# A change to a kernel

A Trainium2 kernel in raw Bass. Each change is traced through the code before it is run; then its result is given, and at the end why.

## The inputs

From the reference program:

~~~python
D_MODEL = 1024
BATCH = 1
SEQ = 512
DEPTH = 1
CHUNK = 64
EPS = 1e-6
NEG_INF = -1e30
ATT_HEADS = 8
ATT_HEAD_DIM = 64
ATT_WIDTH = ATT_HEADS * ATT_HEAD_DIM
LEFT_CHUNKS = 8
BAND_CHUNKS = LEFT_CHUNKS + 1
BAND = BAND_CHUNKS * CHUNK
REL_MAX = 128
REL_BUCKETS = (CHUNK - 1) + REL_MAX + 1
SSM_WIDTH = D_MODEL - ATT_WIDTH
SSM_GROUP = 16
SSM_GROUPS = SSM_WIDTH // SSM_GROUP
SSM_STATE = 64
MIX_WIDTH = ATT_WIDTH + SSM_WIDTH
IN_WIDTH = 3 * ATT_WIDTH + SSM_WIDTH
MEM_LEN = 256
MEM_HEADS = 4
MEM_HEAD_DIM = D_MODEL // MEM_HEADS
PEER_HEADS = 8
PEER_KEYS = 128
PEER_EXPERTS = PEER_KEYS * PEER_KEYS
PEER_TOPK = 16
PEER_QDIM = 256
PEER_BLOCK = 128
DEPTH_2 = 2
SSD_HEAD_DIM = 64
SSD_INNER = D_MODEL
SSD_HEADS = SSD_INNER // SSD_HEAD_DIM
SSD_GROUPS = 2
SSD_STATE = 128
SSD_CONV = 4
SSD_CHUNK = 128
SSD_XBC = SSD_INNER + 2 * SSD_GROUPS * SSD_STATE
MLA_HEADS = D_MODEL // 128
MLA_NOPE = 128
MLA_ROPE = 64
MLA_V = 128
MLA_Q_LORA = D_MODEL // 2
MLA_QBLOCK = 128
def setup_inputs(seed=0):
    out = dict(first_inputs(seed))
    for name, value in second_inputs(seed + 1).items():
        if name != "x":
            out[name + "_2"] = value
    return out
def setup_inputs(seed=0):
    import zlib
    import numpy as np
    out = dict(_drawn_inputs(seed))
    spreads = {}
    factors = {'att_q_g': 2.762,
     'ssm_lam_re': 33.251,
     'ssm_b_glu': 6.856,
     'norm_mem_g': 8.0,
     'norm_memkv_g': 7.022,
     'mem_q_g': 8.0,
     'mem_k_g': 8.0,
     'norm1_g_2': 3.117,
     'ssd_conv_b_2': 8.0,
     'ssd_d_2': 64.0,
     'ssd_norm_g_2': 23.997,
     'mla_q_norm_g_2': 8.0,
     'mla_kv_norm_g_2': 8.0,
     'gdn_norm_g_2': 8.0,
     'norm2_g_2': 2.867,
     'final_norm_g_2': 7.945}
    for name, (base, spread) in spreads.items():
        noise = np.random.default_rng([zlib.crc32(name.encode()), seed]).standard_normal(out[name].shape)
        drawn = base * np.exp(spread * noise) if base else spread * noise
        out[name] = jnp.asarray(drawn.astype(out[name].dtype))
    for name, factor in factors.items():
        out[name] = (out[name] * factor).astype(out[name].dtype)
    return out
~~~

## The kernel

This version passes the check below. Parts that the changes do not touch are left out, as marked.

~~~python
import math
from contextlib import ExitStack, contextmanager
import concourse.bass as bass
from concourse import mybir
F32 = mybir.dt.float32
F32R = mybir.dt.float32r
I32 = mybir.dt.int32
U32 = mybir.dt.uint32
ALU = mybir.AluOpType
ACT = mybir.ActivationFunctionType
AX = mybir.AxisListType
P = 128
T = 512
TT = T // P
D = 1024
DC = D // P
EPS = 1e-6
NEG = -1e30
SLOTS = 4
# ... lines 20 to 25 left out
ROOMS = (160, 160 + ROOM)
class Rooms:
    def __init__(self):
        self.turn, self.left = 0, None
    def enter(self, n):
        assert n <= ROOM
        first = ROOMS[self.turn % 2]
        self.turn += 1
        before, self.left = self.left, range(first, first + n)
        return self.left, before
ROOMS_NOW = [Rooms()]
@contextmanager
def stage(nc, names):
    names = names.split()
    numbers, before = ROOMS_NOW[0].enter(len(names))
# ... lines 41 to 49 left out
class Chain:
    def __init__(self, eng, sem):
        self.eng, self.sem, self.n = eng, sem, 0
# ... lines 53 to 69 left out
class Norm:
    NAMES = "squared_act squared_dve summed rooted inverse spread scaled high low"
    def __init__(self, nc, x, y, chunks, group, tools, width, gain, scratch, banks, pair=None, mean=True, parts=1):
        self.nc, self.x, self.chunks, self.group, self.width, self.gain = nc, x, chunks, group, width, gain
        self.scratch, self.banks, self.pair, self.mean, self.parts = scratch, banks, pair, mean, parts
        buffer, self.eps, self.ident, columns, _ = tools
        self.columns = columns[:, 0:1] if parts == 1 else columns[:, 1:3]
        self.y = scratch if pair else y
        self.groups = chunks // group
        self.tiles = x(0).shape[-1] // P
        n = self.groups * self.tiles * parts
        self.sums, self.root = banks[4][:, 0:n], buffer[:, 0:n]
# ... lines 82 to 91 left out
        nc.scalar.activation(self.root, self.sums, ACT.Sqrt, scale=1.0 / self.width if self.mean else 1.0, bias=self.eps)\
# ... lines 93 to 141 left out
    def beside(self, at, pace=1, source=None):
        self.at, self.pace, self.source = at, pace, source
        return self
    def step(self, i):
# ... lines 146 to 194 left out
class GroupNorm:
    NAMES = "squared added spread rooted inverse scaled high low"
    def __init__(self, nc, x, y, chunks, group, tools, width, gain, scratch, banks, at, pace=1, source=None, pair=None, ones=None):
        self.nc, self.x, self.y, self.chunks, self.group, self.width, self.gain = nc, x, y, chunks, group, width, gain
        self.scratch, self.banks, self.at, self.pace, self.source, self.pair = scratch, banks, at, pace, source, pair
        self.eps, self.ones = tools[1], tools[4] if ones is None else ones
        self.n = x(0).shape[-1]
    def take(self, sems):
        (self.squared, self.added, self.spread, self.rooted, self.inverse, self.scaled, self.high, self.low) = sems
# ... lines 204 to 248 left out
    def pool(self, pool):
        for c in range(self.chunks if self.pair else 0):
            pool.wait_ge(self.high, c + 1)
            self.nc.gpsimd.tensor_tensor(self.pair[1](c), self.y(c), self.pair[0](c).bitcast(F32), ALU.subtract).then_inc(self.low, 1)
class Split:
    NAMES = "high low"
    def __init__(self, nc, x, chunks, pair):
        self.nc, self.x, self.chunks, self.pair = nc, x, chunks, pair
    def take(self, sems):
        self.high, self.low = sems
    def act(self, act):
        for c in range(self.chunks):
            self.nc.scalar.copy(self.pair[0](c), self.x(c)).then_inc(self.high, 1)
    def pe(self, pe):
        pass
    def dve(self, dve):
        for c in range(self.chunks):
            dve.wait_ge(self.high, c + 1)
            self.nc.vector.tensor_tensor(self.pair[1](c), self.x(c), self.pair[0](c).bitcast(F32), ALU.subtract)\
                .then_inc(self.low, 1)
# ... lines 269 to 280 left out
class Weights:
    def __init__(self, nc, held, ring):
        def sem(name):
            return held.enter_context(nc.semaphore(name))
        self.nc, self.ring = nc, ring
        self.wH = held.enter_context(nc.sbuf_tensor("weight_high", [P, HIGHS, D], F32R))
        self.wL = held.enter_context(nc.sbuf_tensor("weight_low", [P, LOWS, D], F32R))
        self.loaded = [sem(f"weight{u}_loaded") for u in range(SLOTS)]
        self.high_made, self.used = sem("weight_high_made"), sem("weight_used")
        self.low_made = [sem(f"weight_low{u}_made") for u in range(LOWS)]
        self.loads = self.highs = self.lows = self.placed = 0
    def load(self, sp, w, at, kc):
        g, self.loads = self.loads, self.loads + 1
        if g >= SLOTS:
            self.wait_low(sp, g - SLOTS)
        sp.dma_start(self.ring[:, g % SLOTS, 0:kc * P], row(w, at)).then_inc(self.loaded[g % SLOTS], 16)
# ... lines 297 to 304 left out
    def split_low(self, eng, ops, kc, at=None):
# ... lines 306 to 311 left out
        ops.tensor_tensor(self.wL[:, g % LOWS, 0:kc * P], self.ring[:, g % SLOTS, 0:kc * P],
                          self.wH[:, g % HIGHS, 0:kc * P].bitcast(F32), ALU.subtract).then_inc(self.low_made[g % LOWS], 1)
# ... lines 314 to 320 left out
class Ahead:
    def __init__(self, weights, w, at, kc=DC):
        self.weights, self.w, self.at, self.kc = weights, w, at, kc
# ... lines 324 to 329 left out
    def low(self, eng, ops):
        for _ in range(2):
            self.weights.split_low(eng, ops, self.kc)
class Fold:
    NAMES = "high low squared added summed rooted inverse"
    def __init__(self, nc, x, chunks, gain, pair, rstd, tools, spare, bank):
        self.nc, self.x, self.chunks, self.gain, self.pair, self.rstd, self.bank = nc, x, chunks, gain, pair, rstd, bank
        _, self.eps, _, _, self.ones = tools
        self.n = x(0).shape[-1]
        self.squares = lambda c: spare[:, c % 2, 0:self.n]
    def take(self, sems):
        self.high, self.low, self.squared, self.added, self.summed, self.rooted, self.inverse = sems
    def act_split(self, act):
        for c in range(self.chunks):
            self.nc.scalar.activation(self.pair[0](c), self.x(c), ACT.Identity, scale=self.gain(c)).then_inc(self.high, 1)
    def dve_split(self, dve):
        for c in range(self.chunks):
            dve.wait_ge(self.high, c + 1)
            self.nc.vector.scalar_tensor_tensor(self.pair[1](c), self.x(c), self.gain(c), self.pair[0](c).bitcast(F32), ALU.mult,
                                                ALU.subtract).then_inc(self.low, 1)
# ... lines 350 to 355 left out
    def dve_add(self, dve):
        for c in range(1, self.chunks):
# ... lines 358 to 360 left out
            self.nc.vector.tensor_tensor(self.rstd, self.rstd, self.squares(c), ALU.add).then_inc(self.added, 1)
    def pe_sum(self, pe):
        pe.wait_ge(self.added, self.chunks - 1)
        self.nc.tensor.matmul(self.bank[:, 0:self.n], self.ones, self.rstd, start=True, stop=True).then_inc(self.summed, 1)
# ... lines 365 to 372 left out
class Normalised:
    NAMES = "scaled high low"
    def __init__(self, nc, fold, pair, room):
        self.nc, self.fold, self.pair, self.room, self.chunks = nc, fold, pair, room, fold.chunks
    def take(self, sems):
        self.scaled, self.high, self.low = sems
    def act(self, act, c):
        act.wait_ge(self.scaled, c + 1)
        self.nc.scalar.copy(self.pair[0](c), self.room(c)).then_inc(self.high, 1)
    def dve(self, dve, c):
        if c < self.chunks:
            self.nc.vector.scalar_tensor_tensor(self.room(c), self.fold.x(c), self.fold.gain(c), self.fold.rstd, ALU.mult, ALU.mult)\
                .then_inc(self.scaled, 1)
        if c > 0:
            dve.wait_ge(self.high, c)
            self.nc.vector.tensor_tensor(self.pair[1](c - 1), self.room(c - 1), self.pair[0](c - 1).bitcast(F32), ALU.subtract)\
                .then_inc(self.low, 1)
class Linear:
    def __init__(self, name, w, at, tiles, kc, x, steps, n=T, behind=None, fed=None, lag=False):
        self.fed, self.lag = fed, lag
        self.name, self.w, self.at, self.tiles, self.kc, self.x, self.steps, self.n, self.behind = \
            name, w, at, tiles, kc, x, steps, n, behind
def linears(nc, name, specs, weights, banks, pre=None, fold=None, fold_late=None, beside=None, spill=None, fill=None, ahead=None,
            norms=(), loads=None, begin=None):
# ... lines 397 to 399 left out
    with stage(nc, " ".join(pre_names + step_names + [f"{name}_moved"])) as (block, *sems):
# ... lines 401 to 405 left out
        tiles = []
# ... lines 407 to 413 left out
        def run_steps(eng, which, i, only=None):
# ... lines 415 to 435 left out
        def _(eng):
            for n, sp in enumerate(specs):
                if fill and n == 2:
                    eng.wait_ge(norms[0].low, norms[0].chunks)
# ... lines 440 to 499 left out
        def _(eng):
            if pre:
                pre.pe(eng)
            for i, (sp, f) in enumerate(tiles):
                maker = next((x for x in specs if x.name == sp.behind), None)
                weights.wait_low(eng, base + i)
                if i >= SLOTS:
                    before, b = tiles[i - SLOTS]
                    eng.wait_ge(before.bank_read, b + 1)
                for c in range(sp.kc):
                    if maker and f == 0:
                        eng.wait_ge(maker.done[-1], c + 1)
                    if sp.fed and f == 0:
                        eng.wait_ge(sp.fed.low, c + 1)
# ... lines 514 to 523 left out
        def _(eng):
# ... lines 525 to 535 left out
            if pre:
                eng.wait_ge(pre.low, pre.chunks)
# ... lines 538 to 555 left out
def part(t, f):
# ... lines 557 to 559 left out
def chunks_of(t, base=0, n=T):
    return lambda c: t[:, base + c, 0:n]
def rmsnorm(nc, name, x, y, chunks, group, tools, width, gain, scratch, banks, mean=True, parts=1, ahead=None):
    alone(nc, name, Norm(nc, x, y, chunks, group, tools, width, gain, scratch, banks, mean=mean, parts=parts), ahead)
def turn(nc, name, src, dst, chunks, tiles, banks, ident):
    with stage(nc, f"{name}_turned {name}_copied") as (block, turned, copied):
        @block.tensor
        def _(pe):
            for c in range(chunks):
                if c >= 4:
                    pe.wait_ge(copied, c - 3)
                for t in range(tiles):
                    last = nc.tensor.transpose(banks[c % 4][:, t * P:(t + 1) * P], src(c)[:, t * P:(t + 1) * P], ident)
                last.then_inc(turned, 1)
        @block.scalar
        def _(act):
            for c in range(chunks):
                act.wait_ge(turned, c + 1)
                nc.scalar.copy(dst[:, :, c * P:(c + 1) * P], banks[c % 4][:, 0:tiles * P].rearrange("p (t n) -> p t n", n=P))\
                    .then_inc(copied, 1)
class GateBeside:
    NAMES = "gate_scaled"
    def __init__(self, nc, weights, w, at, x, rstd, dst, bank, ahead):
        self.nc, self.weights, self.w, self.at, self.x, self.rstd, self.dst, self.bank, self.ahead = \
            nc, weights, w, at, x, rstd, dst, bank, ahead
        self.base = weights.placed
        weights.placed += DC
    def take(self, sems):
        self.scaled, = sems
# ... lines 589 to 593 left out
    def pe(self, pe, j):
        f, quarter = divmod(j, 4)
        if quarter == 0:
            self.weights.wait_low(pe, self.base + f)
            if f:
                pe.wait_ge(self.scaled, f)
# ... lines 600 to 604 left out
    def evict(self, dve, f):
        dve.wait_ge(self.weights.used, self.base + f + 1)
        self.nc.vector.tensor_tensor(self.dst(f), self.bank, self.rstd, ALU.mult).then_inc(self.scaled, 1)
# ... lines 608 to 625 left out
def attention(nc, name, heads, scores, keys, scale, bias, values, depth, place, out, banks, sc, pr, pt, stats, ident,
              aside=None, beside=None, packed=False, in_banks=False):
    jobs = [(h, q) for h in range(heads) for q in range(TT)]
    with stage(nc, f"{name}_scored {name}_masked {name}_max {name}_exp {name}_inv {name}_probs {name}_turned "
# ... lines 630 to 644 left out
        def _(pe):
            def turn(j):
                h, q = jobs[j]
                pe.wait_ge(normed, j + 1)
                if j >= 2:
                    pe.wait_ge(copied, j - 1)
                for k in range(keys(q)):
                    last = nc.tensor.transpose(banks[2 + j % 2][:, k * P:(k + 1) * P], pr[:, j % 3, k * P:(k + 1) * P], ident)
                last.then_inc(turned, 1)
# ... lines 654 to 682 left out
        def _(dve):
# ... lines 684 to 692 left out
            for j, (h, q) in enumerate(jobs):
# ... lines 694 to 698 left out
                if b is None:
                    nc.vector.tensor_scalar(sc[:, j % 2, 0:w], score_banks[j % 3][:, 0:w], scale, None, ALU.mult).then_inc(masked, 1)
# ... lines 701 to 755 left out
def double_angle(nc, link, s, c, tmp, times=3):
# ... lines 757 to 762 left out
def bc(ap, n):
    return ap.unsqueeze(2).to_broadcast([ap.shape[0], ap.shape[1], n])
HEADS1, HD1 = 8, 64
SSM_TILES = 16
# ... lines 767 to 771 left out
def first_block(nc, dram, psum, hT, scratch, ring, weights, rstd, tools, spare, ident, iota):
    banks = [psum[:, b, :] for b in range(8)]
    with ExitStack() as held:
        vec = held.enter_context(nc.sbuf_tensor("vec1", [P, whole(VEC1_N)], F32))[:, 0:VEC1_N]
        both = held.enter_context(ExitStack())
        def col(name, k=0):
            return vec[:, VEC1[name][0] + k:VEC1[name][0] + k + 1]
        def cols(name):
            return vec[:, VEC1[name][0]:VEC1[name][0] + VEC1[name][1]]
        def norm_to(high, low, gain):
            return Norm(nc, chunks_of(hT), None, DC, DC, tools, D, lambda c: col(gain, c), chunks_of(scratch), banks,
                        pair=(chunks_of(high), chunks_of(low)))
        def folded(x, gain, pair, rstd):
            return Fold(nc, x, DC, lambda c: col(gain, c), pair, rstd, tools, spare, banks[7])
        def scaled_to(dst, rstd, n=T):
            return [("dve", True, lambda f, ps, s: nc.vector.tensor_tensor(dst[:, f, 0:n], ps, rstd, ALU.mult))]
        qkT = both.enter_context(nc.sbuf_tensor("qkT", [P, 8, T], F32))
        def tokens(t):
            return t.rearrange("p a (k n) -> p (a k) n", n=MEM)
        mkT, memT = tokens(qkT[:, 0:4, :]), tokens(qkT[:, 4:8, :])
        def mix():
            with ExitStack() as phase:
# ... lines 794 to 800 stand in the diff
                        sp.dma_start(hT[:].rearrange("p c n -> p (c n)"), dram["xT"]).then_inc(loaded, 16)
                        sp.dma_start(vec, dram["vec1"]).then_inc(loaded, 16)
                        ahead = Ahead(weights, dram["w_in"], 0)
                        ahead.sp(sp)
                        sp.wait_ge(loaded, 32)
                    @block.vector
                    def _(dve):
                        for k in range(2):
# ... lines 809 to 819 stand in the diff
                    qk = Linear("mix_qk", dram["w_in"], 0, 8, DC, x, scaled_to(qkT, rstd), fed=fold)
                    norm_qk = GroupNorm(nc, chunks_of(qkT), chunks_of(qkT), 8, 1, tools, HD1, lambda c: col("att_q_g" if c < 4 else "att_k_g"),
                                        chunks_of(scratch), banks, 2, source=qk, ones=halves)
                    linears(nc, "mix_in", [qk, Linear("mix_v", dram["w_in"], 8, 4, DC, x, scaled_to(vT, rstd)),
                                           Linear("mix_u", dram["w_in"], 12, 4, DC, x, scaled_to(uT, rstd))],
                            weights, banks, fold=fold, norms=[norm_qk, ssm], loads=ssm.loads)
                    turn(nc, "mix_v", chunks_of(vT), vS, 4, TT, banks, ident)
                with tables:
                    ssm.turns(tables, scratch)
                    def half(h):
                        return slice(64 * (h % 2), 64 * (h % 2) + 64)
                    attention(nc, "band", HEADS1,
                              lambda h, q: [(qkT[half(h), h // 2, q * P:(q + 1) * P], qkT[half(h), 4 + h // 2, 0:(q + 1) * P])],
                              lambda q: q + 1, HD1 ** -0.5, lambda h, q: ssm.bias[:, h, 384 - 128 * q:512],
                              lambda h, k: vS[:, k, h * HD1:(h + 1) * HD1], HD1, half,
                              lambda h: mixT[half(h), h // 2, :], banks, *attention_memory(scratch, ring, spare), ident,
                              aside=ssm, in_banks=True)
                    state_space(nc, dram, ssm, col, uT, vS, banks, scratch, ring, hT)
                gated_unit(nc, dram, cols, uT, mixT, vS, banks, scratch, Ahead(weights, dram["w_mem_k"], 0), memT)
                with ExitStack() as out:
                    yH = out.enter_context(nc.sbuf_tensor("mixed_high", [P, DC, T], F32R))
                    yL = out.enter_context(nc.sbuf_tensor("mixed_low", [P, DC, T], F32R))
# ... lines 842 to 854 left out
        def memory():
            with ExitStack() as phase:
# ... lines 857 to 859 left out
                with ExitStack() as projection:
                    mvT = projection.enter_context(nc.sbuf_tensor("mvT", [P, 8, MEM], F32))
                    xH = projection.enter_context(nc.sbuf_tensor("mem_x_high", [P, DC, T], F32R))
                    xL = projection.enter_context(nc.sbuf_tensor("mem_x_low", [P, DC, T], F32R))
# ... lines 864 to 876 left out
                with ExitStack() as turning:
                    turned_probs = turning.enter_context(nc.sbuf_tensor("turned_probs", [P, SLOTS, 8 * P], F32))
                    attention(nc, "memory", 8,
                          lambda h, q: [(mqT[:, 2 * (h // 2) + c, q * P:(q + 1) * P], mkT[:, 2 * (h // 2) + c, :]) for c in range(2)],
                          lambda q: 2, 256 ** -0.5, lambda h, q: None,
                          lambda h, k: mv[:, k, h * P:(h + 1) * P], P, lambda h: slice(0, P),
                          lambda h: moT[:, h, :], banks, *attention_memory(scratch, turned_probs, spare), ident)
                with ExitStack() as out:
                    yH = out.enter_context(nc.sbuf_tensor("mem_y_high", [P, DC, T], F32R))
                    yL = out.enter_context(nc.sbuf_tensor("mem_y_low", [P, DC, T], F32R))
                    pair = (chunks_of(yH), chunks_of(yL))
                    pre = Split(nc, chunks_of(moT), DC, pair)
                    linears(nc, "mem_out", [Linear("mem_o", dram["w_mem_o"], 0, 8, DC, pair, add_steps(nc, hT), fed=pre)], weights,
                            banks, pre=pre, ahead=Ahead(weights, dram["w_peer_q"], 0))
        mix()
        memory()
        both.close()
# ... lines 894 to 900 stand in the diff
        self.nc, self.dram, self.cols = nc, dram, cols
        self.par = sb("ssm_par", [P, 13, N])
        self.mag = self.par[:, 2, :]
        self.turns_int = sb("turns_int", [P, N], I32)
        self.power = sb("power", [P, 9, 2, N])
        self.cre, self.cim, self.c1, self.c2 = (mixT[:, 4 + k, :].rearrange("p (n w) -> p n w", w=32) for k in range(4))
# ... lines 907 to 915 stand in the diff
    def loads(self, sp):
        for dst, name in ((self.cre, "c_re"), (self.cim, "c_im")):
            sp.dma_start(dst.rearrange("p a b -> p (a b)"), self.dram[name]).then_inc(self.loaded, 16)
        sp.dma_start(self.bre[:].rearrange("p a b -> p (a b)"), self.dram["b_re"]).then_inc(self.loaded, 16)
        sp.dma_start(self.bim[:].rearrange("p a b -> p (a b)"), self.dram["b_im"]).then_inc(self.loaded, 16)
        sp.wait_ge(self.fold.low, self.fold.chunks)
        sp.wait_ge(self.fold.added, self.fold.chunks - 1)
        sp.dma_start(self.bias[:].rearrange("p h n -> p (h n)"), self.dram["bias"]).then_inc(self.bias_loaded, 16)
    def act_at(self, act, i):
        step, lre, mag, sn, cs = (self.par[:, k, :] for k in range(5))
        if i == 1:
            self.nc.scalar.activation(step, self.cols("log_step"), ACT.Exp).then_inc(self.step_done, 1)
        if i == 3:
            act.wait_ge(self.angles, 2)
            self.nc.scalar.activation(mag, lre, ACT.Exp).then_inc(self.exps, 1)
# ... lines 931 to 934 left out
    def dve_at(self, dve, i):
        nc, cols = self.nc, self.cols
        step, lre, mag, sn, cs, tmp, turns, fr, fi, den, zr_, th, aim = (self.par[:, k, :] for k in range(13))
# ... lines 938 to 940 left out
        link = self.link
        if i == 2:
            dve.wait_ge(self.step_done, 1)
            link(v.tensor_tensor(th, cols("lam_im"), step, ALU.mult))
            v.tensor_tensor(lre, cols("lam_re"), step, ALU.mult).then_inc(self.angles, 1)
            sine(nc, link, th, turns, self.turns_int[:], sn, cs).then_inc(self.angles, 1)
# ... lines 947 to 949 left out
    def pool(self, pool):
        power, cre, cim, c1, c2, cols = self.power, self.cre, self.cim, self.c1, self.c2, self.cols
        step, lre, mag, sn, cs, tmp, turns, fr, fi, den, zr_, th, aim = (self.par[:, k, :] for k in range(13))
        g = self.nc.gpsimd
        link = Chain(pool, self.pool_step)
        pool.wait_ge(self.exps, 1)
        pool.wait_ge(self.sines, 2)
        for _ in range(3):
# ... lines 958 to 960 left out
            link(g.tensor_scalar(sn, tmp, 2.0, None, ALU.mult))
        link(g.tensor_tensor(den, cols("lam_re"), cols("lam_re"), ALU.mult))
        link(g.tensor_tensor(tmp, cols("lam_im"), cols("lam_im"), ALU.mult))
        g.tensor_tensor(den, den, tmp, ALU.add).then_inc(self.squared, 1)
        pool.wait_ge(self.squared, 1)
        link(g.tensor_scalar(power[:, 0, 0, :], cs, 1.0, None, ALU.mult))
        link(g.tensor_scalar(power[:, 0, 1, :], sn, 1.0, None, ALU.mult))
        for k in range(8):
            c_, s_, c2_, s2_ = power[:, k, 0, :], power[:, k, 1, :], power[:, k + 1, 0, :], power[:, k + 1, 1, :]
            link(g.tensor_tensor(tmp, s_, s_, ALU.mult))
            link(g.tensor_tensor(c2_, c_, c_, ALU.mult))
# ... lines 972 to 977 stand in the diff
        link(g.tensor_tensor(fr, zr_, cols("lam_re"), ALU.mult))
        link(g.tensor_tensor(tmp, aim, cols("lam_im"), ALU.mult))
        link(g.tensor_tensor(fr, fr, tmp, ALU.add))
        link(g.tensor_tensor(fi, aim, cols("lam_re"), ALU.mult))
        link(g.tensor_tensor(tmp, zr_, cols("lam_im"), ALU.mult))
        link(g.tensor_tensor(fi, fi, tmp, ALU.subtract))
        pool.wait_ge(self.inverse, 1)
        link(g.tensor_tensor(fr, fr, den, ALU.mult))
        link(g.tensor_tensor(fi, fi, den, ALU.mult))
        pool.wait_ge(self.loaded, 64)
        link(g.tensor_tensor(c1, cre, bc(fr, 32), ALU.mult))
        link(g.tensor_tensor(c2, cim, bc(fi, 32), ALU.mult))
        link(g.tensor_tensor(c1, c1, c2, ALU.subtract))
        link(g.tensor_tensor(cre, cre, bc(fi, 32), ALU.mult))
        link(g.tensor_tensor(cim, cim, bc(fr, 32), ALU.mult))
        link(g.tensor_tensor(c2, cre, cim, ALU.add))
        link(g.tensor_scalar(c2, c2, -1.0, None, ALU.mult))
# ... lines 995 to 1033 stand in the diff
        def _(sp):
            for f in range(4):
                sp.dma_start(glu[:, f, :], row(dram["w_glu"], f)).then_inc(glu_loaded, 16)
            sp.dma_start(hT[:].rearrange("p c n -> p (c n)"), dram["xT"]).then_inc(x_loaded, 16)
            sp.wait_ge(glu_loaded, 64)
            sp.wait_ge(x_loaded, 16)
        @block.tensor
        def _(pe):
            def project(i):
                g, k = divmod(i, 4)
                s = slice(32 * k, 32 * k + 32)
                if i >= 2:
                    pe.wait_ge(rotated, i - 1)
                nc.tensor.matmul(banks[2 * (i % 2)], bre[s, g, :], uT[s, g, :], start=True, stop=True)
                nc.tensor.matmul(banks[2 * (i % 2) + 1], bim[s, g, :], uT[s, g, :], start=True, stop=True).then_inc(b_ready, 1)
            project(0)
            project(1)
            for i in range(N):
                g, k = divmod(i, 4)
                if i + 2 < N:
                    project(i + 2)
                pe.wait_ge(products, i + 1)
                for n, c in enumerate((c1, cre, c2, c2)):
                    last = nc.tensor.matmul(banks[4 + g][32 * k:32 * k + 32, :], c[:, i, :], sets[i % 2][:, 4 + n, :],
                                            start=(n == 0), stop=(n == 3), skip_group_check=True)
                last.then_inc(y_ready, 1)
        @block.vector
# ... lines 1061 to 1081 stand in the diff
                    .then_inc(summed, 1)
        @block.gpsimd
        def _(pool):
            for i in range(N):
# ... lines 1086 to 1096 stand in the diff
                act.wait_ge(summed, g + 1)
                nc.scalar.activation(uT[:, g, :], uT[:, g, :], ACT.Gelu).then_inc(activated, 1)
def gated_unit(nc, dram, cols, uT, mixT, glu, banks, scratch, ahead, memT):
    bglu = cols("b_glu")
    with stage(nc, "glu_done gate_ready gated memory_loaded") as (block, done, gate, gated, memory_loaded):
        @block.sync
        def _(sp):
            ahead.sp(sp)
            sp.dma_start(memT.rearrange("p c n -> p (c n)"), dram["memT"]).then_inc(memory_loaded, 16)
            sp.wait_ge(memory_loaded, 16)
# ... lines 1107 to 1124 left out
        def _(dve):
            for f in range(4):
                dve.wait_ge(gate, f + 1)
                nc.vector.tensor_tensor(mixT[:, 4 + f, :], uT[:, f, :], scratch[:, f, :], ALU.mult).then_inc(gated, 1)
# ... lines 1129 to 1136 left out
def experts(nc, dram, hT, folded, scaled_to, rstd, weights, scratch, banks, ident, iota, spare):
    with ExitStack() as held:
        def sb(name, shape, dt=F32):
            return held.enter_context(nc.sbuf_tensor(name, shape, dt))
# ... lines 1141 to 1145 left out
        with ExitStack() as projection:
            xH = projection.enter_context(nc.sbuf_tensor("peer_x_high", [P, DC, T], F32R))
            xL = nc.alloc_sbuf_tensor_at("peer_x_low", [P, DC, T], F32R, offset=behind_keys)
# ... lines 1149 to 1154 left out
def choose_and_dot(nc, dram, weights, xnH, xnL, iota, room, qT, keys, hT, scratch, banks, ident, spare, rstd):
# ... lines 1156 to 1159 left out
    with ExitStack() as held:
        def sb(name, shape, dt=F32):
            return held.enter_context(nc.sbuf_tensor(name, shape, dt))
        A = sb("dot_act", [P, 4, T])
        first, second, gateT = spare[:, 0, :], spare[:, 1, :], rstd
# ... lines 1165 to 1180 left out
        with stage(nc, "spilled scored kept dve_step logits exps gates_ready turned laid hot used tokens_done block_filled "
# ... lines 1182 to 1185 left out
            def _(sp):
                sp.dma_start(dram["stream"], hT[:].rearrange("p c n -> p (c n)")).then_inc(spilled, 16)
# ... lines 1188 to 1304 left out
            def _(dve):
# ... lines 1306 to 1323 left out
                def choose(t):
# ... lines 1325 to 1342 left out
                    v.tensor_tensor(gate, top[:], top[:, :, 0:1].to_broadcast([P, PH, TOP]), ALU.subtract).then_inc(logits, 1)
# ... lines 1344 to 1355 left out
                    v.tensor_tensor(gate, gate, bc(sums, TOP), ALU.mult).then_inc(gates_ready, 1)
# ... lines 1357 to 1373 left out
class Fetched:
    def __init__(self, nc, held):
        self.A, self.G = [held.enter_context(nc.sbuf_tensor(n, [P, HELD, T], F32)) for n in ("activations", "gates_in")]
        self.a_in = [held.enter_context(nc.semaphore(f"act{u}_loaded")) for u in range(HELD)]
        self.g_in = [held.enter_context(nc.semaphore(f"gate{u}_loaded")) for u in range(HELD)]
# ... lines 1379 to 1385 left out
def combine(nc, dram, weights, fetched, hT, banks, rope, ahead):
# ... lines 1387 to 1389 left out
    with ExitStack() as held:
        def sb(name, shape, dt=F32):
            return held.enter_context(nc.sbuf_tensor(name, shape, dt))
        aH, aL = sb("act_high", [P, 2, T], F32R), sb("act_low", [P, 2, T], F32R)
        with stage(nc, "weighed act_high_ready act_low_ready summed added refilled " + rope.NAMES) as (
# ... lines 1395 to 1399 left out
            def _(sp):
                for n in range(4):
                    fetch(sp, n)
                for n in range(PK):
# ... lines 1404 to 1408 left out
                    if n == 4:
                        sp.dma_start(hT[:].rearrange("p c n -> p (c n)"), dram["stream"]).then_inc(refilled, 16)
# ... lines 1411 to 1436 left out
            def _(dve):
# ... lines 1438 to 1443 left out
                for n in range(PK):
# ... lines 1445 to 1447 left out
                    v.tensor_tensor(aL[:, n % 2, :], A[:, n % HELD, :], aH[:, n % 2, :].bitcast(F32), ALU.subtract).then_inc(act_low, 1)
# ... lines 1449 to 1453 left out
                for d in range(DC):
# ... lines 1455 to 1458 left out
                    v.tensor_tensor(hT[:, d, :], hT[:, d, :], banks[d], ALU.add).then_inc(added, 1)
# ... lines 1460 to 1465 left out
DT_ROWS, BETA_ROWS, A_ROWS = 0, 32, 64
SSD_HEADS, GDN_HEADS = 16, 8
GDN_SCALE = 128 ** -0.5
class RopeTables:
    NAMES = "positions_loaded reduced sines_done dve_step"
    def __init__(self, nc, dram, const, cosT, sinT, vecs, scratch):
        self.nc, self.dram, self.const, self.cosT, self.sinT, self.vecs = nc, dram, const, cosT, sinT, vecs
        self.turns_int, self.pos = scratch[:, 3, :].bitcast(I32), scratch[:, 0, :].bitcast(I32)
        self.ang, self.turns, self.tmp = scratch[:, 1, :], scratch[:, 2, :], scratch[:, 4, :]
# ... lines 1475 to 1486 left out
    def dve_at(self, dve, n):
# ... lines 1488 to 1493 left out
        if n == 18:
            sine(self.nc, self.link, self.ang, self.turns, self.turns_int, self.sinT, self.cosT).then_inc(self.reduced, 1)
# ... lines 1496 to 1510 left out
def second_block(nc, dram, psum, hT, scratch, ring, weights, rstd, tools, spare, ones, ident):
    banks = [psum[:, b, :] for b in range(8)]
    with ExitStack() as held:
        def sb(name, shape, dt=F32):
            return held.enter_context(nc.sbuf_tensor(name, shape, dt))
# ... lines 1516 to 1524 left out
        xH = sb("x_high", [P, DC, T], F32R)
        xL = sb("x_low", [P, DC, T], F32R)
# ... lines 1527 to 1533 left out
        def col(name, k=0):
            return vec[:, bass.ds(VEC2[name][0] + k, 1)]
# ... lines 1536 to 1538 left out
        def scaled_to(dst):
            return ("dve", True, lambda f, ps, s: nc.vector.tensor_tensor(part(dst, f), ps, rstd, ALU.mult))
# ... lines 1541 to 1548 left out
        def folded(gain):
            return Fold(nc, chunks_of(hT), DC, lambda c: col(gain, c), xn, rstd, tools, spare, banks[7])
        def gate_and_out(name, n, y, mixT, fed=None, home=scratch):
            gate = Linear(f"{name}_gate", dram["w_gate"], layer * 24 + 8 * n, 8, DC, xn,
                          [scaled_to(home), act_in(home, ACT.Sigmoid)])
            if n == 2:
                steps = [("dve", True, lambda f, ps, s: nc.vector.tensor_tensor(part(mixT, f), part(home, f), ps, ALU.mult))]
            else:
                steps = [("dve", True, lambda f, ps, s: nc.vector.tensor_tensor(part(home, f), part(home, f), ps, ALU.mult)),
# ... lines 1558 to 1560 left out
        for layer in range(LAYERS):
            vec = vecs[:, layer]
            yT = hT
            with ExitStack() as mix:
                room = mix.enter_context(nc.sbuf_tensor(f"gdn_v{layer}", [P, whole(8 * (T + 3))], F32))
                vT = room[:, 0:8 * (T + 3)].rearrange("p (c n) -> p c n", n=T + 3)
# ... lines 1567 to 1569 left out
                mix.enter_context(nc.sbuf_tensor(f"mixed_offset{layer}", [P, 480], F32))
                mixT = mix.enter_context(nc.sbuf_tensor(f"mixed{layer}", [P, 8, T], F32))
# ... lines 1572 to 1612 left out
            with ExitStack() as mlp:
                halves = [[mlp.enter_context(nc.sbuf_tensor(f"up_{n}{k}_{layer}", [P, 8, T], F32R)) for n in ("high", "low")]
# ... lines 1615 to 1617 left out
                def up(q):
                    high, low = halves[q % 2]
# ... lines 1620 to 1627 left out
class NarrowRows:
    NAMES = "shifted magnitude logs rates beta_ready dve_step rows_ready turned copied"
    def __init__(self, nc, small, cum, smallN, cumN, col, ones, banks, ident, scratch, at, source):
        self.nc, self.small, self.cum, self.dst, self.col, self.ones, self.banks, self.ident = \
            nc, small, cum, (smallN, cumN), col, ones, banks[5:7], ident
        self.x, self.neg_abs, self.e, self.rate = scratch[:, 7, :], scratch[:, 4, :], scratch[:, 5, :], scratch[:, 6, 0:1]
        self.at, self.source = at, source
# ... lines 1635 to 1659 left out
    def dve_at(self, dve, i):
        v = self.nc.vector
        x, e, small, cum, ones = self.x, self.e, self.small, self.cum, self.ones
# ... lines 1663 to 1693 left out
def duality(nc, dram, layer, xn, yT, xdt, ahead, z_steps, small, cum, smallN, cumN, col, cst, ones, ring, weights, rstd, banks, ident, scratch, acc):
    with ExitStack() as held:
        def sb(name, shape, dt=F32):
            return held.enter_context(nc.sbuf_tensor(f"{name}_{layer}", shape, dt))
# ... lines 1698 to 1711 left out
        with stage(nc, "turned scaled b_turned b_copied cb_done cb_copied row_spread last_copied exps dve_step ends_ready") as (
                block, turned, scaled, b_turned, b_copied, cb_done, cb_copied, spread, last_copied, exps, dve_step, ends):
            @block.tensor
            def _(pe):
                for j in range(8):
                    t, half = divmod(j, 2)
# ... lines 1718 to 1748 left out
            def _(dve):
                v = nc.vector
                link = Chain(dve, dve_step)
                for j in range(8):
                    t, half = divmod(j, 2)
# ... lines 1754 to 1855 left out
def latent_attention(nc, dram, layer, qT, latents, yT, xn, col, cst, ones, weights, rstd, banks, ident, scratch, tools, spare, cosT, sinT):
    with ExitStack() as held:
        def sb(name, shape, dt=F32):
            return held.enter_context(nc.sbuf_tensor(f"{name}_{layer}", shape, dt))
        rotated = sb("mla_rotated", [P, 4, T])
# ... lines 1861 to 1864 left out
        with ExitStack() as up:
            qH, qL = [up.enter_context(nc.sbuf_tensor(f"mla_cq_{n}{layer}", [P, 4, T], F32R)) for n in ("high", "low")]
            kH, kL = [up.enter_context(nc.sbuf_tensor(f"mla_ckv_{n}{layer}", [P, 2, T], F32R)) for n in ("high", "low")]
# ... lines 1868 to 1871 left out
            def scaled(dst, r):
# ... lines 1873 to 1919 left out
def delta_rule(nc, dram, psum, layer, yT, vT, small, cum, smallN, cumN, col, cst, ones, ring, weights, rstd, banks, ident, scratch, tools,
               spare, xn, fold, acc, hT, ahead):
    B4 = 4
    with ExitStack() as held:
        def sb(name, shape, dt=F32):
            return held.enter_context(nc.sbuf_tensor(f"{name}_{layer}", shape, dt))
# ... lines 1926 to 1933 left out
        with ExitStack() as projection:
            squares = projection.enter_context(nc.sbuf_tensor(f"gdn_squares{layer}", [P, 8, T], F32))
            qk = Linear("gdn_qk", dram["w_gdn_in"], layer * 17 + 1, 8, DC, xn,
# ... lines 1937 to 1965 left out
        for hb in range(2):
            heads = [4 * hb + x for x in range(B4)]
            g0 = A_ROWS + 4 * hb
            b0 = BETA_ROWS + 4 * hb
# ... lines 1970 to 2051 left out
                    def turn(x):
                        if x:
                            pe.wait_ge(v_scaled, x)
                            pe.wait_ge(k_scaled, x)
                        for n, src in enumerate((vT[:, heads[x]], xp[:, 4 + heads[x] // 2])):
                            for t in range(TT):
                                s = slice(t * P, (t + 1) * P)
                                last = nc.tensor.transpose(banks[6 + n][:, s], src[:, s], ident)
                        last.then_inc(turned, 1)
# ... lines 2061 to 2185 left out
        def sb(name, shape, dt=F32):
            return held.enter_context(nc.sbuf_tensor(name, shape, dt))
        ROOMS_NOW[0] = Rooms()
        psum = held.enter_context(nc.psum_tensor("banks", [P, 8, 512], F32))
        hT = sb("hT", [P, DC, T])
        scratch = sb("scratch", [P, 8, T])
        ring = sb("ring", [P, SLOTS, 8 * P])
        spare = sb("spare", [P, 2, T])
        ones = sb("ones", [P, P])
# ... lines 2195 to 2197 left out
        ident = sb("ident", [P, P])
        iota = sb("iota", [P, PK])
        rstd = sb("rstd", [P, T])[:]
        weights = Weights(nc, held, ring)
        tools = (roots, eps, ident[:], columns, ones[:])
# ... lines 2203 to 2223 left out
        banks = [psum[:, b, :] for b in range(8)]
# ... lines 2225 to 2257 left out
    d["w_in"] = _tiles(a["w_in"][0])
# ... lines 2259 to 2281 left out
                 att_k_g=_cols(np.tile(a["att_k_g"][0], 2)), lam_re=state(a["ssm_lam_re"][0]),
# ... lines 2283 to 2295 left out
    at = np.cumsum([0, 1024, 1536, 16, 512, 256, 64, 2048, 1024, 8, 8, 3072])
    part = lambda l, n: a["w_in"][l][:, at[n]:at[n + 1]]
# ... lines 2298 to 2359 left out
    dram = {n[3:]: nc.dram_tensor(n, v.shape, mybir.dt.from_np(v.dtype), kind="ExternalInput").ap()
            for n, v in arrays.items()}
# ... lines 2362 to 2368 left out
~~~

## The check

Each version is built for the chip and then run in the instruction-level simulator with its race detector on. The run must end, and the outputs must be finite and agree with the reference within bounds. A version can fail by a data race, a semaphore race, a deadlock, NaN or inf, wrong values, a read of memory that it has not written, or a refusal by the build. The simulator fills memory that was never written with NaN and refuses most reads of bytes that still belong to an earlier tile.

## Change 1, to the kernel above

~~~diff
--- before.py
+++ after.py
@@ -794,7 +794,7 @@
                 uT = phase.enter_context(nc.sbuf_tensor("uT", [P, 4, T], F32))
                 vS = phase.enter_context(nc.sbuf_tensor("vS", [P, TT, 512], F32))
                 mixT = phase.enter_context(nc.sbuf_tensor("mixT", [P, 8, T], F32))
-                halves = mixT[:, 0, 0:P]
+                halves = vS[:, 2, 0:P]
                 with stage(nc, "inputs_loaded") as (block, loaded):
                     @block.sync
                     def _(sp):
@@ -809,11 +809,11 @@
                             nc.vector.memset(halves[64 * k:64 * k + 64, 64 * k:64 * k + 64], 1.0)
                             nc.vector.memset(halves[64 * k:64 * k + 64, 64 - 64 * k:128 - 64 * k], 0.0)
                 tables = phase.enter_context(ExitStack())
-                ssm = StateTables(nc, tables, dram, col, cols, mixT, hT)
+                ssm = StateTables(nc, tables, dram, col, cols, mixT, hT, vS)
+                vT = mixT[:, 0:4, :]
                 with ExitStack() as projection:
                     xH = projection.enter_context(nc.sbuf_tensor("mix_x_high", [P, DC, T], F32R))
                     xL = projection.enter_context(nc.sbuf_tensor("mix_x_low", [P, DC, T], F32R))
-                    vT = projection.enter_context(nc.sbuf_tensor("vT", [P, 4, T], F32))
                     x = (chunks_of(xH), chunks_of(xL))
                     fold = folded(chunks_of(hT), "mix_g", x, rstd)
                     ssm.fold = fold
@@ -894,7 +894,7 @@
         experts(nc, dram, hT, lambda pair: folded(chunks_of(hT), "peer_g", pair, rstd), scaled_to, rstd, weights, scratch, banks, ident, iota, spare)
 class StateTables:
     NAMES = "c_loaded step_done angles_ready exps_done sines_done dve_step bias_loaded pool_step squared inverse"
-    def __init__(self, nc, held, dram, col, cols, mixT, hT):
+    def __init__(self, nc, held, dram, col, cols, mixT, hT, vS):
         def sb(name, shape, dt=F32):
             return held.enter_context(nc.sbuf_tensor(name, shape, dt))
         N = SSM_TILES
@@ -907,9 +907,14 @@
         self.bre = sb("bre", [P, 4, 128])
         self.bim = sb("bim", [P, 4, 128])
         self.bias = hT
+        self.big = vS[:, 0:2, :].rearrange("p a b -> p (a b)")
+        self.turns_at = nc.sbuf_base
+        self.first_half = sb("turns_first", [P, 2, N, T // 2])
     def turns(self, held, scratch):
-        self.Er = held.enter_context(self.nc.sbuf_tensor("Er", [P, SSM_TILES, T], F32))
-        self.Ei = held.enter_context(self.nc.sbuf_tensor("Ei", [P, SSM_TILES, T], F32))
+        assert self.nc.sbuf_base == self.turns_at + 4 * 2 * SSM_TILES * (T // 2)
+        self.second_half = held.enter_context(self.nc.sbuf_tensor("turns_second", [P, 2, SSM_TILES, T // 2], F32))
+        E = self.nc.alloc_sbuf_tensor_at("turns", [P, 2, 2, SSM_TILES, T // 2], F32, offset=self.turns_at)
+        self.Er, self.Ei = (lambda i: E[:, :, 0, i, :]), (lambda i: E[:, :, 1, i, :])
         self.big = scratch[:, 0:2, :].rearrange("p a b -> p (a b)")
     def take(self, sems):
         self.loaded, self.step_done, self.angles, self.exps, self.sines, self.dve_step, self.bias_loaded, self.pool_step, self.squared, self.inverse = sems
@@ -972,6 +977,10 @@
             link(g.tensor_tensor(c2_, c2_, tmp, ALU.subtract))
             link(g.tensor_tensor(s2_, s_, c_, ALU.mult))
             link(g.tensor_scalar(s2_, s2_, 2.0, None, ALU.mult))
+        link(g.memset(self.first_half[:, 0, :, 0:1], 1.0))
+        link(g.memset(self.first_half[:, 1, :, 0:1], 0.0))
+        for k in range(self.EARLY):
+            self.double(g, link, k)
         link(g.tensor_tensor(zr_, mag, cs, ALU.mult))
         link(g.tensor_scalar(zr_, zr_, -1.0, None, ALU.add))
         link(g.tensor_tensor(aim, mag, sn, ALU.mult))
@@ -995,39 +1004,44 @@
         link(g.tensor_scalar(cre, c1, -1.0, None, ALU.mult))
         pool.wait_ge(self.bias_loaded, 16)
         g.memset(self.bias[0:64, :, 448:512], NEG)
-    LAST = 8
+    EARLY, LAST, ACT_FROM = 7, 8, 13
     def batch(self, k):
         return min(SSM_TILES, 1024 >> k)
+    def double(self, ops, link, k, before=None):
+        n, m = 1 << k, self.batch(k)
+        first = self.first_half
+        tmp = self.big[:, 0:m * n].rearrange("p (m n) -> p m n", n=n)
+        for t0 in range(0, SSM_TILES, m):
+            t = slice(t0, t0 + m)
+            c_, s_ = bc(self.power[:, k, 0, t], n), bc(self.power[:, k, 1, t], n)
+            if before:
+                before(t0 + m)
+            for which, op in ((0, ALU.subtract), (1, ALU.add)):
+                new = first[:, which, t, n:2 * n] if k < self.LAST else self.second_half[:, which, t, :]
+                link(ops.tensor_tensor(tmp, first[:, 1 - which, t, 0:n], s_, ALU.mult))
+                if k < self.LAST:
+                    link(ops.tensor_tensor(new, first[:, which, t, 0:n], c_, ALU.mult))
+                link(ops.tensor_tensor(new, new, tmp, op))
     def rotations(self, eng, ops, step, scaled):
-        N, power, Er, Ei, big = SSM_TILES, self.power, self.Er, self.Ei, self.big
         link = Chain(eng, step)
-        link(ops.memset(Er[:, :, 0:1], 1.0))
-        link(ops.memset(Ei[:, :, 0:1], 0.0))
-        for k in range(self.LAST + 1):
-            n, m = 1 << k, self.batch(k)
-            tmp = big[:, 0:m * n].rearrange("p (m n) -> p m n", n=n)
-            for t0 in range(0, N, m):
-                t = slice(t0, t0 + m)
-                c_, s_ = bc(power[:, k, 0, t], n), bc(power[:, k, 1, t], n)
-                if k == self.LAST:
-                    eng.wait_ge(scaled, 2 * (t0 + m))
-                for old, other, new, op in ((Er, Ei, Er, ALU.subtract), (Ei, Er, Ei, ALU.add)):
-                    link(ops.tensor_tensor(tmp, other[:, t, 0:n], s_, ALU.mult))
-                    if k < self.LAST:
-                        link(ops.tensor_tensor(new[:, t, n:2 * n], old[:, t, 0:n], c_, ALU.mult))
-                    link(ops.tensor_tensor(new[:, t, n:2 * n], new[:, t, n:2 * n], tmp, op))
+        for k in range(self.EARLY, self.LAST):
+            self.double(ops, link, k)
+        self.double(ops, link, self.LAST, lambda tiles: eng.wait_ge(scaled, 2 * tiles))
     def act_aside(self, act, j, step, scaled):
-        k, n = self.LAST, 1 << self.LAST
-        if j == 19:
-            act.wait_ge(step, 2 + sum(6 * (SSM_TILES // self.batch(x)) for x in range(k)))
-        for t in (2 * (j - 19), 2 * (j - 19) + 1) if 19 <= j < 27 else ():
-            for E in (self.Er, self.Ei):
-                self.nc.scalar.activation(E[:, t, n:2 * n], E[:, t, 0:n], ACT.Copy, scale=self.power[:, k, 0, t:t + 1]).then_inc(scaled, 1)
+        k, j = self.LAST, j - self.ACT_FROM
+        if j == 0:
+            act.wait_ge(step, sum(6 * (SSM_TILES // self.batch(x)) for x in range(self.EARLY, k)))
+        for t in (2 * j, 2 * j + 1) if 0 <= j < SSM_TILES // 2 else ():
+            for which in range(2):
+                self.nc.scalar.activation(self.second_half[:, which, t, :], self.first_half[:, which, t, :], ACT.Copy,
+                                          scale=self.power[:, k, 0, t:t + 1]).then_inc(scaled, 1)
 def state_space(nc, dram, tables, col, uT, glu, banks, scratch, ring, hT):
     N = SSM_TILES
     mag, Er, Ei, cre, c1, c2, bre, bim = (tables.mag, tables.Er, tables.Ei, tables.cre, tables.c1, tables.c2, tables.bre,
                                           tables.bim)
     sets = [scratch[:], ring[:].rearrange("p s (two n) -> p (s two) n", two=2)]
+    def by_half(x):
+        return x.rearrange("p (a n) -> p a n", a=2)
     with stage(nc, "b_ready turned_in scanned products y_ready y_summed y_activated dve_step glu_loaded x_loaded") as (
             block, b_ready, rotated, scanned, products, y_ready, summed, activated, dve_step, glu_loaded, x_loaded):
         @block.sync
@@ -1061,21 +1075,28 @@
         def _(dve):
             v = nc.vector
             link = Chain(dve, dve_step)
-            for i in range(N):
-                w, b0, b1 = sets[i % 2], banks[2 * (i % 2)], banks[2 * (i % 2) + 1]
+            def rotate(i):
+                b0, b1 = by_half(banks[2 * (i % 2)]), by_half(banks[2 * (i % 2) + 1])
+                w0, w1 = (by_half(sets[i % 2][:, k, :]) for k in range(2))
                 dve.wait_ge(b_ready, i + 1)
-                v.tensor_tensor(w[:, 0, :], b0, Er[:, i, :], ALU.mult)
-                v.tensor_tensor(w[:, 1, :], b1, Er[:, i, :], ALU.mult)
-                link(v.tensor_tensor(b1, b1, Ei[:, i, :], ALU.mult))
-                v.tensor_tensor(b0, b0, Ei[:, i, :], ALU.mult)
-                link(v.tensor_tensor(w[:, 0, :], w[:, 0, :], b1, ALU.add))
-                v.tensor_tensor(w[:, 1, :], w[:, 1, :], b0, ALU.subtract).then_inc(rotated, 1)
+                v.tensor_tensor(w0, b0, Er(i), ALU.mult)
+                v.tensor_tensor(w1, b1, Er(i), ALU.mult)
+                link(v.tensor_tensor(b1, b1, Ei(i), ALU.mult))
+                v.tensor_tensor(b0, b0, Ei(i), ALU.mult)
+                link(v.tensor_tensor(w0, w0, b1, ALU.add))
+                v.tensor_tensor(w1, w1, b0, ALU.subtract).then_inc(rotated, 1)
+            def scan(i):
+                w, m = sets[i % 2], mag[:, i:i + 1].to_broadcast([P, T])
                 if i >= 2:
                     dve.wait_ge(products, i - 1)
                 dve.wait_ge(rotated, i + 1)
-                m = mag[:, i:i + 1].to_broadcast([P, T])
-                link(v.tensor_tensor_scan(w[:, 2, :], m, w[:, 0, :], 0.0, ALU.mult, ALU.add))
+                v.tensor_tensor_scan(w[:, 2, :], m, w[:, 0, :], 0.0, ALU.mult, ALU.add)
                 v.tensor_tensor_scan(w[:, 3, :], m, w[:, 1, :], 0.0, ALU.mult, ALU.add).then_inc(scanned, 1)
+            rotate(0)
+            for i in range(N):
+                if i + 1 < N:
+                    rotate(i + 1)
+                scan(i)
             for g in range(4):
                 dve.wait_ge(y_ready, 4 * g + 4)
                 v.scalar_tensor_tensor(uT[:, g, :], uT[:, g, :], col("ssm_d", g), banks[4 + g], ALU.mult, ALU.add)\
@@ -1086,11 +1107,11 @@
                 pool.wait_ge(scanned, i + 1)
                 if i >= 2:
                     pool.wait_ge(y_ready, i - 1)
-                w = sets[i % 2]
-                nc.gpsimd.tensor_tensor(w[:, 4, :], w[:, 2, :], Er[:, i, :], ALU.mult)
-                nc.gpsimd.tensor_tensor(w[:, 5, :], w[:, 3, :], Ei[:, i, :], ALU.mult)
-                nc.gpsimd.tensor_tensor(w[:, 6, :], w[:, 3, :], Er[:, i, :], ALU.mult)
-                nc.gpsimd.tensor_tensor(w[:, 7, :], w[:, 2, :], Ei[:, i, :], ALU.mult).then_inc(products, 1)
+                w = [by_half(sets[i % 2][:, k, :]) for k in range(8)]
+                nc.gpsimd.tensor_tensor(w[4], w[2], Er(i), ALU.mult)
+                nc.gpsimd.tensor_tensor(w[5], w[3], Ei(i), ALU.mult)
+                nc.gpsimd.tensor_tensor(w[6], w[3], Er(i), ALU.mult)
+                nc.gpsimd.tensor_tensor(w[7], w[2], Ei(i), ALU.mult).then_inc(products, 1)
         @block.scalar
         def _(act):
             for g in range(4):
~~~

### Trace

1. Hunks in order.
- `halves` moves from `mixT[:, 0, 0:P]` to `vS[:, 2, 0:P]`.
- `vT` becomes `mixT[:, 0:4, :]`; its own tensor goes; `StateTables` takes `vS`.
- `__init__`: `big` is `vS[:, 0:2]`; new `first_half` [P, 2, 16, 256]; `turns()` adds `second_half` and an alias `E` over both; `Er`, `Ei` become functions.
- `pool`: two memsets and doublings k = 0..6 move to GpSimd inside `mix_in`, on the `pool_step` chain.
- `double`, `rotations`, `act_aside`: k = 7 and 8 remain in attention; ScalarE starts at job 13; the count on `step` changes.
- `state_space` VectorE: split into `rotate` and `scan`, `rotate(i + 1)` issued before `scan(i)`, `link` dropped from the first scan; semaphores `rotated`, `scanned`, `products`, `b_ready`.
- `state_space` GpSimd: operands viewed as [P, 2, 256].

2. Do the new homes overlap? `halves` is row 2 of `vS`, `big` rows 0 and 1, so they are disjoint. `cre, cim, c1, c2` are `mixT[:, 4 + k]`, `vT` is rows 0 to 3. `turn` overwrites `vS` and reads `vT` in a later stage; attention writes `mixT[half(h), h // 2]` (rows 0 to 3) in the stage after that. The body of `stage` is left out; each stage is its own block. `halves` is written by four memsets covering all 128 x 128 before the norm reads it.

3. Space. `first_half` is 2 x 16 x 256 x 4 = 32768 bytes per partition; `vT` frees 8192. During projection the growth is 24576 bytes, with `xH` and `xL` at 32768 and no `vT`: 32768 + 32768 = 65536. The passing code held `Er` and `Ei`, 65536 bytes, on the same base during attention. The new projection peak and the new attention total (32768 + 32768) both equal that figure.

4. Does the assert hold? `first_half` is the last `sb` of `__init__`, `projection` closes before `turns()`, so the base returns to `turns_at + 32768`, which is 4 x 2 x 16 x 256. `E[:, a, which, i, :]` has offset a x 8192 + which x 4096 + i x 256 elements: a = 0 matches `first_half[:, which, i]`, a = 1 matches `second_half`. `Er(i)` is [P, 2, 256] with step 8192, inside the 16-bit step limit that the Trainium skill, SBUF — State Buffer, gives, and inside the 16384-element row of `E`.

5. Who writes the bytes read under the name `turns`? They are written as `turns_first` and `turns_second`, never as `turns`. All 256 columns of each are filled (steps 6 and 7). The kernel already places `peer_x_low` with `alloc_sbuf_tensor_at`, though how the simulator treats a read through a second name over live tensors is not in the printed lines. This stays open as a smaller risk.

6. Doublings on GpSimd. k = 0: n = 1, m = 16, `tmp` 16 elements, writes column 1. k = 3: n = 8, writes 8:16. k = 6: n = 64, m = min(16, 16) = 16, `tmp` 1024 elements, the full size of `big`; writes 64:128. Each pass reads 0:n and writes n:2n, every instruction through `link`. `tmp` is written before it is read. `power[:, k]` for k up to 8 comes from the linked instructions just above. `bc` operands on GpSimd are SBUF only, hence legal. The local `tmp` of `pool` is `par[:, 5]`, untouched by `double`.

7. Attention part. `turns()` rebinds `big` to `scratch[:, 0:2]` before `rotations` is traced. k = 7: n = 128, m = 8, two batches x 2 x 3 = 12 links. `act_aside` waits for sum over range(7, 8) of 6 x (16 // 8) = 12, which agrees. Jobs 13 to 20 give j = 0..7, t = 0..15, 32 increments of `scaled`. k = 8: m = 4, waits `scaled` at 8, 16, 24, 32, each covering tiles below t0 + 4 for both values of `which`. Values: new = first x c (ScalarE) minus or plus other x s, as before. The counts close. The lines that place `rotations` are left out.

8. Deadlock in the reordered loop? `rotate(i + 1)` needs `b_ready >= i + 2`. TensorE issues `project(0)`, `project(1)`, then per trip i `project(i + 2)` (needs `rotated >= i + 1`) before waiting on `products >= i + 1`. `rotate(1)` needs `project(1)`: free. `rotate(2)`, before `scan(1)`, needs `project(2)`, which needs only `rotated >= 1`. `rotate(3)` needs `project(3)`, behind `products >= 1`, from `scan(0)`, already issued. `rotate(15)` needs `project(15)`, behind `products >= 13`, from `scan(12)`, issued earlier. No cycle forms.

9. Dropped `link` on the first scan. `scan(i)` writes `w[:, 2]`, then `w[:, 3]`, different rows; neither reads the other. GpSimd waits `scanned >= i + 1`, raised by the second scan on the same FIFO queue. The same pattern orders the four GpSimd products under one increment. The link did a second job, though, which step 10 follows.

10. Reuse of rows 0 and 1 of a set. The VectorE stream is `rotate(0), rotate(1), scan(0), rotate(2), scan(1), ...`. `scan(0)` reads `sets[0][:, 0]` and `sets[0][:, 1]`; the next instructions are `v.tensor_tensor(w0, b0, Er(2), ...)` and `v.tensor_tensor(w1, b1, Er(2), ...)`, writing those same rows, since 2 % 2 = 0. Does a wait lie between? The only one is `dve.wait_ge(b_ready, 3)`. `project(2)` raises it after `rotated >= 1`, which precedes `scan(0)`. So `b_ready >= 3` says nothing of the scans' completion. VectorE never waits on `scanned`, and neither scan is linked.

11. How did the passing code order this? There iteration i + 2 overwrote set i % 2 only after iteration i + 1, whose links, whose `rotated` wait and whose linked scan all lay after the scans of i in the stream; from i + 1 = 2 onward `products >= i` was waited too. Now the overwrite directly follows the reads. The Trainium skill, VectorE: DVE Perf Modes, warns that the drain between two VectorE instructions is a start gap and no fence, and that an instruction which is not held starts earlier. Its measurement concerns read after write; for write after read it gives none. The printed lines therefore hold no semaphore edge from the scans of i to the writes of `rotate(i + 2)`, for every i from 0 to 13.

12. One comparison weakens this. Inside `rotate`, `v.tensor_tensor(w1, b1, Er)` reads `b1` and the next line overwrites `b1` with no wait between, in the old code as well; `b0` has a link between its read and overwrite. So a same-engine write after read by `tensor_tensor` ran clean in the passing version. Here both accesses go through one FIFO queue, each streaming in order, with the writer issued after the reader. Step 11 is corrected: the missing edge is of a kind that the queue order covers for a later write.

13. Remaining edges. `scan(i)` waits `rotated >= i + 1` for its inputs and `products >= i - 1` before overwriting rows 2 and 3. `project(i + 2)` waits `rotated >= i + 1` before reusing banks `2 * (i % 2)`; VectorE meanwhile works in the other pair. GpSimd keeps `y_ready >= i - 1`.

14. Weighing. Counts, shapes, space and values close. Two risks remain: the unwaited overwrite of rows 0 and 1 after `scan(i)`, and the reads through the alias `turns`. The riskiest new access is `v.tensor_tensor(w0, b0, Er(i), ALU.mult)` behind the scans; it is closed only by VectorE queue order, its PSUM inputs by `dve.wait_ge(b_ready, i + 1)`. The forecast is a pass, with a data race as the next most likely result.

Verdict before the run: it passes the check (chance of passing: 62 in 100).

### Result

The version read memory that it had not written, or went out of bounds.

~~~text
RuntimeError: Attempt to read data for sbuf tensor turns_1190 (id: 33) accessed memory that's potentially conflicting with
  - turns_first (line 899, 
~~~

## Trying a fix

Step 5 named this risk and left it open. `turns_1190` (id 33) is the alias `E`; `turns_first`, with line 899, is `first_half`, allocated through `sb` and written under that name. The list is cut after 899. Reads must use the two owning tensors.

~~~diff
--- before.py
+++ after.py
@@ -914,6 +914,6 @@
         assert self.nc.sbuf_base == self.turns_at + 4 * 2 * SSM_TILES * (T // 2)
         self.second_half = held.enter_context(self.nc.sbuf_tensor("turns_second", [P, 2, SSM_TILES, T // 2], F32))
-        E = self.nc.alloc_sbuf_tensor_at("turns", [P, 2, 2, SSM_TILES, T // 2], F32, offset=self.turns_at)
-        self.Er, self.Ei = (lambda i: E[:, :, 0, i, :]), (lambda i: E[:, :, 1, i, :])
+        both = (self.first_half, self.second_half)
+        self.Er, self.Ei = (lambda i: [E[:, 0, i, :] for E in both]), (lambda i: [E[:, 1, i, :] for E in both])
         self.big = scratch[:, 0:2, :].rearrange("p a b -> p (a b)")
     def take(self, sems):
@@ -1041,6 +1041,9 @@
                                           tables.bim)
     sets = [scratch[:], ring[:].rearrange("p s (two n) -> p (s two) n", two=2)]
-    def by_half(x):
-        return x.rearrange("p (a n) -> p a n", a=2)
+    def times(ops, dst, src, E):
+        for a in range(2):
+            s = slice(a * (T // 2), (a + 1) * (T // 2))
+            last = ops.tensor_tensor(dst[:, s], src[:, s], E[a], ALU.mult)
+        return last
     with stage(nc, "b_ready turned_in scanned products y_ready y_summed y_activated dve_step glu_loaded x_loaded") as (
             block, b_ready, rotated, scanned, products, y_ready, summed, activated, dve_step, glu_loaded, x_loaded):
@@ -1077,11 +1080,11 @@
             link = Chain(dve, dve_step)
             def rotate(i):
-                b0, b1 = by_half(banks[2 * (i % 2)]), by_half(banks[2 * (i % 2) + 1])
-                w0, w1 = (by_half(sets[i % 2][:, k, :]) for k in range(2))
+                b0, b1 = banks[2 * (i % 2)], banks[2 * (i % 2) + 1]
+                w0, w1 = (sets[i % 2][:, k, :] for k in range(2))
                 dve.wait_ge(b_ready, i + 1)
-                v.tensor_tensor(w0, b0, Er(i), ALU.mult)
-                v.tensor_tensor(w1, b1, Er(i), ALU.mult)
-                link(v.tensor_tensor(b1, b1, Ei(i), ALU.mult))
-                v.tensor_tensor(b0, b0, Ei(i), ALU.mult)
+                times(v, w0, b0, Er(i))
+                times(v, w1, b1, Er(i))
+                link(times(v, b1, b1, Ei(i)))
+                times(v, b0, b0, Ei(i))
                 link(v.tensor_tensor(w0, w0, b1, ALU.add))
                 v.tensor_tensor(w1, w1, b0, ALU.subtract).then_inc(rotated, 1)
@@ -1108,9 +1111,9 @@
                 if i >= 2:
                     pool.wait_ge(y_ready, i - 1)
-                w = [by_half(sets[i % 2][:, k, :]) for k in range(8)]
-                nc.gpsimd.tensor_tensor(w[4], w[2], Er(i), ALU.mult)
-                nc.gpsimd.tensor_tensor(w[5], w[3], Ei(i), ALU.mult)
-                nc.gpsimd.tensor_tensor(w[6], w[3], Er(i), ALU.mult)
-                nc.gpsimd.tensor_tensor(w[7], w[2], Ei(i), ALU.mult).then_inc(products, 1)
+                w = [sets[i % 2][:, k, :] for k in range(8)]
+                times(nc.gpsimd, w[4], w[2], Er(i))
+                times(nc.gpsimd, w[5], w[3], Ei(i))
+                times(nc.gpsimd, w[6], w[3], Er(i))
+                times(nc.gpsimd, w[7], w[2], Ei(i)).then_inc(products, 1)
         @block.scalar
         def _(act):
~~~

Every table read now goes through the tensor that was written, and each product is made as two runs of 256 columns. Only the second run carries an increment, so `rotated`, `products` and the chain keep their counts, and queue order covers the first run. No bytes are added. What remains is the unwaited overwrite of rows 0 and 1 after `scan(i)`, which the alias error may have hidden, and more instructions in the stage. Chance of passing: 82 in 100.

The patched version failed with a data race.

~~~text
RaceCondition: Single-core race (core 0)
WRITE(scratch) without proper synchronization with prior op READ(scratch) which is DVE instruction #233, but this WRITE is only synchronized with DVE instructions through #231.
Prior Instruction I-2164 : DVE TensorScalarPtr wait:S[turned_in]>=1 out=[dt.float32@scratch_set+1024:[[4096, 128], [1, 512]]] in=[dt.float32@ssm_par_set+32:[[208, 128], [0, 512]], 0, dt.float32@scratch_set:[[4096, 128], [1, 512]]] op0=AluOpType.mult reverse0=False op1=AluOpType.add reverse1=False apply_transpose=False is_tensor_scalar_addr=False is_scalar_tensor_tensor=True is_tensor_tensor_scan=True negate_second_output=False 
Current Instruction I-2167 : DVE TensorTensor wait:S[b_ready]>=3 out=[dt.float32@scratch_set:[[4096, 128], [1, 256]]] in=[dt.float32@banks_set:[[4096, 128], [1, 256]], dt.float32@turns_first_set+512:[[8192, 128], [1, 256]]] op=AluOpType.mult 
~~~

### A second try, on top of the first

The conflict over `turns` is gone; a second fault that it hid now shows, the risk of steps 10 and 11 that step 12 dismissed. DVE instruction #233, I-2164, is the first scan of `scan(0)`: it waits `turned_in` >= 1, reads row 0 of `scratch` and writes row 2 (offset 1024). I-2167 is the first product of `rotate(2)`: it waits `b_ready` >= 3 and overwrites columns 0 to 255 of row 0. That count came through `rotated`, raised before the scans, so I-2167 is ordered only after DVE instructions through #231. The change set this off by issuing `rotate(i + 1)` directly behind `scan(i - 1)`. A wait must separate those scans from the next writes of their set. At the head of `rotate` it covers both rows, for `scratch` and `ring` alike.

~~~diff
--- before.py
+++ after.py
@@ -1082,4 +1082,6 @@
                 b0, b1 = banks[2 * (i % 2)], banks[2 * (i % 2) + 1]
                 w0, w1 = (sets[i % 2][:, k, :] for k in range(2))
+                if i >= 2:
+                    dve.wait_ge(scanned, i - 1)
                 dve.wait_ge(b_ready, i + 1)
                 times(v, w0, b0, Er(i))
~~~

`scan(i - 2)` raises `scanned` to i - 1 on its second scan, whose completion also covers the first, and it is issued just before `rotate(i)`. The new wait therefore orders both row reads before the overwrite and can always be met. GpSimd keeps its own waits on `scanned`, and no count changes. The remaining risk is a later hidden race, in the reordered loop or the stages after it; the other edges there are waited, so a pass is likely. Chance of passing: 88 in 100.

The patched version passed the check.

The run confirms both patches together; no chip ran it. The wait cures the race, and ends the overlap of `rotate(i)` with unfinished scans. Each table product is now two instructions, and `turns_at` with its assert serves nothing. "Reads must use the two owning tensors" is too strong: views of one tensor would do. "The other edges there are waited" is false: `b1` is read in `times(v, w1, b1, Er(i))`, then overwritten with no wait between. The second try also derives #231 from the wrong wait. Counting VectorE instructions back from #233, #231 is the linked sum into `w0` in `rotate(1)`, while `rotated` >= 1 reaches only #222, the end of `rotate(0)`. So the bound appears to come from that `link`; the body of `Chain` is left out.

## Why change 1 failed

The first rule comes from the message and the description of the check, not from a skill page: bytes belong to the tensor that last wrote them, and most reads under another name are refused. Before the change `Er` and `Ei` were tensors written and read under their own names. By the code only the checker objects to the alias, since the offsets of `E` match both halves (chip not run).

The second rule comes from the race report: queue order alone does not clear an overwrite of bytes that a scan on the same engine reads. The overwrite needs a wait whose count is reached only after that scan. In the passing kernel the links, the `rotated` wait and the linked scan of iteration i + 1 lay between the scans of i and the overwrite. Keeping the dropped `link` would have ordered only the first scan, so row 1, read by the second, would have stayed open. A wait on `scanned`, raised by the second scan, covers both.

The trace in hindsight. Step 5 found the first fault: "They are written as `turns_first` and `turns_second`, never as `turns`." It then set the finding aside: "how the simulator treats a read through a second name over live tensors is not in the printed lines." The description of the check says that the simulator "refuses most reads of bytes that still belong to an earlier tile", and the diff shows `E` only inside the read lambdas `Er` and `Ei`. `peer_x_low` was no precedent: it is likely the low half of a fold's pair, which `dve_split` writes under its own name before any read.

Step 14 ranked this fault, certain on every schedule, below a possible race. The race was there too. Steps 10 and 11 had it right, and step 12 withdrew it by analogy with the `b1` pair. The first try's run showed that the analogy does not carry over to the scans, and the patched version passed once they were waited for. Step 14 repeats the error where it calls the write of row 0 behind the scans closed by VectorE queue order. The counts in steps 3, 4, 6 and 7 recount correctly.

To carry over. When a change lays a tensor over others with `alloc_sbuf_tensor_at`, check that its first access to each byte is a write under its own name. Where data must be written in parts and read whole, check that the parts are views of one tensor. When a loop is reordered, find for each buffer that a later iteration reuses a wait before its next write whose count is reached only after its last read, or an explicit drain between the two (the wait on `b_ready` lay between the two and did not cover the scans), and do not let one unflagged pair stand in for another.
